# A change to a kernel

A Trainium2 kernel in raw Bass. Each change is traced through the code before it is run; then its result is given, and at the end why.

## The inputs

From the reference program:

~~~python
D_MODEL = 1024
BATCH = 1
SEQ = 2048
DEPTH = 1
POOL_WINDOWS = (2, 4, 8, 16)
POOL_GROUP = D_MODEL // 16
D_A = POOL_GROUP * len(POOL_WINDOWS)
N_HEADS = 8
HEAD_DIM = 64
D_B = N_HEADS * HEAD_DIM
Q_BLOCK = 128
SSM_GROUP = 16
D_C = D_MODEL // 4
SSM_GROUPS = D_C // SSM_GROUP
SSM_STATE = 64
DT_MIN = 0.001
DT_MAX = 0.1
DEEPNORM_ALPHA = (2.0 * DEPTH) ** 0.25
DEEPNORM_BETA = (8.0 * DEPTH) ** -0.25
LN_EPS = 1e-5
N_BRANCHES = 3
IN_SIZES = (D_A, D_A,
            D_B, D_B, D_B,
            N_HEADS,
            D_B,
            D_C, D_C,
            N_BRANCHES * D_MODEL)
IN_SPLITS = tuple(int(v) for v in np.cumsum(IN_SIZES)[:-1])
D_IN = int(sum(IN_SIZES))
F_OFFSET = D_A * 2 + D_B * 3
kernel_name = "hybrid_pool_fox_s5_gated_deepnorm"
~~~

The reference program's inputs, by name, type and shape:

~~~text
x: float32 [1, 2048, 1024]
w_in: float32 [1, 1024, 6152]
b_in: float32 [1, 6152]
pool_w: float32 [1, 4, 64, 64]
pool_scale: float32 [1, 256]
ssm_a_re: float32 [1, 16, 64]
ssm_a_im: float32 [1, 16, 64]
ssm_log_dt: float32 [1, 16]
ssm_b_re: float32 [1, 16, 64, 16]
ssm_b_im: float32 [1, 16, 64, 16]
ssm_c_re: float32 [1, 16, 16, 64]
ssm_c_im: float32 [1, 16, 16, 64]
ssm_d: float32 [1, 256]
w_glu: float32 [1, 256, 256]
b_glu: float32 [1, 256]
w_up_a: float32 [1, 256, 1024]
w_up_b: float32 [1, 512, 1024]
w_up_c: float32 [1, 256, 1024]
w_out: float32 [1, 1024, 1024]
ln_g: float32 [1, 1024]
ln_b: float32 [1, 1024]
~~~

## The kernel

This version passes the check below. Parts that the changes do not touch are left out, as marked.

~~~python
from contextlib import ExitStack
import numpy as np
import concourse.bass as bass
from concourse import mybir
F32 = mybir.dt.float32
F32R = mybir.dt.float32r
BF16 = mybir.dt.bfloat16
ACT = mybir.ActivationFunctionType
ALU = mybir.AluOpType
AX_X = mybir.AxisListType.X
P = 128
D = 1024
S = 2048
KT = D // P
HALF = S // 2
BANK = 512
NCH = HALF // BANK
# ... lines 18 to 23 left out
GROUPS, GC, STATES = 16, 16, 64
TAU = 8
CHUNKS = HALF // TAU
ALPHA = 2.0 ** 0.25
EPS = 1e-5
T_ZA, T_SIL, T_QKV, T_GATE = 2, 8, 12, 24
T_HALF = T_ZA + T_SIL + T_QKV
ZCF = D_C + HEADS
# ... lines 32 to 40 left out
def stage_project(nc, io, scr, ident, x_hi, x_lo, x_raw, w_hi, w_lo, w_raw):
    with ExitStack() as ctx:
        def sb(name, shape, dt=F32):
            return ctx.enter_context(nc.sbuf_tensor(name, shape, dt))
        def sem(name):
            return ctx.enter_context(nc.semaphore(name))
        wcf_hi = sb("wcf_hi", [P, KT, ZCF], F32R)
        wcf_lo, wcf_raw = low_with_raw(nc, ctx, "wcf_lo", [P, KT, ZCF])
        bias = sb("bias", [P, T_HALF])
        bcf = sb("bcf", [P, ZCF])
        sig = sb("sig", [P, HALF])
        zout = [sb(f"zout{i}", [P, HALF]) for i in range(2)]
        pool_u = [sb(f"pool_u{i}", [P, 16 + HALF]) for i in range(2)]
# ... lines 54 to 57 left out
        tmp = sb("tmp", [P, 2, 16 + HALF])
        pool_a, pool_b = tmp[:, 0, :], tmp[:, 1, :]
        zs = sb("zs", [P, GROUPS, TAU, GC])
        zs_flat = zs[:].rearrange("p g t h -> p (g t h)")
        zs_y = zs_flat.rearrange("p (t c) -> p t c", t=TAU)
        glu_v = zs_flat.rearrange("p (e t) -> p e t", e=2)
        u_sb = sb("u_sb", [P, GROUPS, CHUNKS])
        yT = u_sb[:].rearrange("p g c -> p (g c)").rearrange("p (j t) -> p j t", j=2)
        xs = sb("xs", [P, GROUPS, CHUNKS + 1])
        xw = sb("xw", [P, GROUPS, CHUNKS + 1])
        m_in = sb("m_in", [P, GROUPS, P])
        m_out = sb("m_out", [P, GROUPS, TAU + 1, GC])
        toep = sb("toep", [P, GROUPS, P])
        kern = xw[0:GC, :, 0:P]
        fcum = m_in[0:HEADS].rearrange("p g c -> p (g c)")
        bx, by, cx, cy, bb, bw = (sb(n, [P, GROUPS, GC]) for n in ("bx", "by", "cx", "cy", "bb", "bw"))
        dT = sb("dT", [GC, GROUPS])
        (are, aim, dt, mag, ang, rnd, red, sn, sh, den, abr, abi, nr, t0, t1, t2, t3, cr, ci) = (
            sb(n, [P, GROUPS]) for n in ("are", "aim", "dt", "mag", "ang", "rnd", "red", "sn", "sh", "den", "abr",
                                         "abi", "nr", "t0", "t1", "t2", "t3", "cr", "ci"))
        pw_r, pw_i, po_r, po_i = (sb(n, [P, GROUPS, TAU + 1]) for n in ("pw_r", "pw_i", "po_r", "po_i"))
        rv_r, rv_i = (sb(n, [P, GROUPS, TAU]) for n in ("rv_r", "rv_i"))
        q_r, q_i, q_s = (sb(n, [P, 7, GROUPS]) for n in ("q_r", "q_i", "q_s"))
# ... lines 81 to 83 left out
        zf = sb("zf", [P, 2, TAU, HEADS])
        zf_m = sb("zf_m", [P, 2, TAU, HEADS])
        one = sb("one", [HEADS, 1])
        tile_ps = [ctx.enter_context(nc.psum_tensor(f"tile_ps{i}", [P, HALF], F32)) for i in range(2)]
# ... lines 88 to 91 left out
        (x_split_hi, x_split, w_split_hi, w_split, cf_loaded, cf_split_hi, cf_split, consts, pool_w_zero, pool_w_in,
         tile_done, tile_out, sig_ready, aux_full, aux_free, pool_stored, glu_stored, dve_step, pool_step, act_step, dt_ready,
         arg_ready, mag_ready, ang_ready, sin_ready, coefs, in_table, out_table, kern_ready, toep_zero, toep_set,
         pooled, v_ready, scanned, glu_in, glu_sig, glu_out, yT_in, gelu_done, pool_out, f_arg, f_exp, f_ln,
         f_done, f_stored) = (
            sem(n) for n in (
                "x_split_hi", "x_split", "w_split_hi", "w_split", "cf_loaded", "cf_split_hi", "cf_split", "consts",
                "pool_w_zero", "pool_w_in", "tile_done", "tile_out", "sig_ready", "aux_full", "aux_free",
                "pool_stored", "glu_stored", "dve_step", "pool_step", "act_step", "dt_ready", "arg_ready", "mag_ready", "ang_ready",
                "sin_ready", "coefs", "in_table", "out_table", "kern_ready", "toep_zero", "toep_set", "pooled",
                "v_ready", "scanned", "glu_in", "glu_sig", "glu_out", "yT_in", "gelu_done", "pool_out", "f_arg",
# ... lines 103 to 110 stand in the diff
                 (are[0:64], io["a_re"]), (are[64:P], io["a_re"]), (aim[0:64], io["a_im"]), (aim[64:P], io["a_im"]),
                 (dt[:], io["log_dt"].partition_broadcast(P)),
                 (bx[0:64], io["b_re"]), (bx[64:P], io["b_im"]), (by[0:64], io["b_im"]), (by[64:P], io["b_re"]),
                 (cx[0:64], io["c_re"]), (cx[64:P], io["c_im"]), (cy[0:64], io["c_im"]), (cy[64:P], io["c_re"]),
                 (dT[:], io["d_skip"]), (pool_s[:], io["pool_scale"]), (pool_edge[:], io["pool_edge"]),
# ... lines 116 to 119 left out
        def _(sp):
            def load_w(row, n):
                sp.dma_start(w_raw[n % 2][:], row).then_inc(w_loaded[n % 2], 16)
            def store(dst, hf, u, n):
                sp.wait_ge(tile_out, n + 1)
                sp.dma_start(dst[:, hf * HALF:(hf + 1) * HALF], zout[u][:]).then_inc(z_stored[u], 16)
# ... lines 126 to 128 left out
            for hf in range(2):
                n0 = hf * T_HALF
                if hf == 0:
                    load_w(row(0), 0)
                else:
                    sp.wait_ge(tile_done, n0)
                for k in range(KT):
                    sp.dma_start(x_raw[:, k, :],
                                 io["xT"][k * P:(k + 1) * P, hf * HALF:(hf + 1) * HALF]).then_inc(x_loaded[k], 16)
                if hf == 0:
                    load_w(row(1), 1)
                    sp.dma_start(wcf_raw[:], io["w_cf"]).then_inc(cf_loaded, 16)
                for i in range(T_ZA):
                    sp.wait_ge(tile_done, n0 + i + 1)
                    load_w(row(i + 2), n0 + i + 2)
                with sp.Fori(0, T_SIL // 2) as i:
                    for u in range(2):
                        sp.wait_ge(tile_done, i * 2 + (n0 + T_ZA + u + 1))
                        load_w(w_rows[bass.ds(i * (2 * P) + (T_ZA + u + 2) * P, P)], u)
                        store(scr["silT"][bass.ds(i * (2 * P) + u * P, P)], hf, u, i * 2 + (n0 + T_ZA + u))
                with sp.Fori(0, T_QKV // 2 - 1) as i:
                    for u in range(2):
                        sp.wait_ge(tile_done, i * 2 + (n0 + T_ZA + T_SIL + u + 1))
                        load_w(w_rows[bass.ds(i * (2 * P) + (T_ZA + T_SIL + u + 2) * P, P)], u)
                        store(scr["qkvT"][bass.ds(i * (2 * P) + u * P, P)], hf, u, i * 2 + (n0 + T_ZA + T_SIL + u))
                for u in range(2):
                    n = n0 + T_HALF - 2 + u
                    sp.wait_ge(tile_done, n + 1)
                    load_w(row(u + hf * T_HALF), n + 2)
                    store(scr["qkvT"][(T_QKV - 2 + u) * P:(T_QKV - 1 + u) * P], hf, u, n)
            for u in range(2):
                sp.wait_ge(z_stored[u], 16 * (T_SIL + T_QKV))
                sp.wait_ge(w_loaded[u], 16 * (T_HALF + 1))
        @block.scalar
        def _(act):
            def split_w(par, loaded):
                act.wait_ge(w_loaded[par], loaded)
                act.activation(w_hi[par][:], w_raw[par][:], ACT.Copy).then_inc(w_split_hi, 1)
# ... lines 167 to 170 left out
            for dst, src in SMALL:
                act.dma_start(dst, src).then_inc(consts, 16)
            for hf in range(2):
                n0 = hf * T_HALF
                if hf == 0:
                    split_w(0, 16)
                    split_x(0, range(KT))
                    split_w(1, 16)
                    act.wait_ge(cf_loaded, 16)
                    act.activation(wcf_hi[:], wcf_raw[:], ACT.Copy).then_inc(cf_split_hi, 1)
                for i in range(T_ZA):
                    split_w(i, 8 * n0 + 32)
# ... lines 183 to 190 left out
                with act.Fori(0, T_SIL // 2) as i:
                    for u in range(2):
                        act.wait_ge(tile_done, i * 2 + (n0 + T_ZA + u + 1))
                        act.wait_ge(tile_out, i * 2 + (n0 + T_ZA + u))
                        act.activation(sig[:], tile_ps[u][:], ACT.Sigmoid,
                                       bias=bias[:, bass.ds(i * 2 + (T_ZA + u), 1)]).then_inc(sig_ready, 1)
                        split_w(u, i * 16 + (8 * n0 + 48))
                with act.Fori(0, T_QKV // 2 - 2) as i:
                    for u in range(2):
                        split_w(u, i * 16 + (8 * (n0 + T_SIL) + 48))
                if hf == 1:
                    act.wait_ge(f_arg, 1)
                    act.activation(zf[:], zf[:], ACT.Exp, scale=-1.0).then_inc(f_exp, 1)
                    act.wait_ge(f_exp, 1)
                    act.activation(zf[:], zf[:], ACT.Ln, bias=1.0).then_inc(f_ln, 1)
                for u in range(2):
                    split_w(u, 8 * (n0 + T_HALF))
                for j in range(2):
                    act.wait_ge(yT_in, 2 * (2 * hf + j + 1))
                    act.activation(yT[:, j, :], yT[:, j, :], ACT.Gelu_apprx_tanh).then_inc(gelu_done, 1)
                if hf == 0:
                    for u in range(2):
                        split_w(u, 8 * T_HALF + 16)
                    split_x(1, range(KT // 2))
                for e in range(2):
                    act.wait_ge(glu_in, 2 * (2 * hf + e + 1))
                    act.activation(glu_v[:, e, :], glu_v[:, e, :], ACT.Sigmoid).then_inc(glu_sig, 1)
                if hf == 0:
                    split_x(1, range(KT // 2, KT))
                else:
                    split_w(0, 16 * (T_HALF + 1))
        @block.vector
        def _(dve):
            step = [0]
            def link(ins):
                step[0] += 1
                ins.then_inc(dve_step, 1)
                dve.wait_ge(dve_step, step[0])
            def split_w(par, n):
                dve.wait_ge(w_split_hi, n + 1)
                dve.tensor_tensor(w_lo[par][:], w_raw[par][:], w_hi[par][:].bitcast(F32),
                                  ALU.subtract).then_inc(w_split, 1)
# ... lines 233 to 237 left out
            def bank(name, hf, i):
                n = uses[name, hf] + i
                dve.wait_ge(aux_full, n + 1)
                return aux_ps[n % 4]
# ... lines 242 to 271 left out
            def window_sums(hf):
                N = 16 + HALF
                for i in range(2):
                    u = pool_u[i]
                    dve.tensor_copy(carry[:, i, :], u[:, HALF:N])
# ... lines 277 to 283 left out
                        link(dve.tensor_tensor(pool_b[64:P, 16:32], pool_b[64:P, 16:32], pool_edge[64:P, i, :],
                                               ALU.mult))
                    dve.scalar_tensor_tensor(u[0:64, 16:N], pool_a[0:64, 16:N], 1.0 / WINDOWS[2 * i],
                                             u[0:64, 16:N], ALU.mult, ALU.subtract)
# ... lines 288 to 293 stand in the diff
                if hf == 0:
                    split_w(0, 0)
                    split_x(0, range(KT))
                    split_w(1, 1)
                    dve.wait_ge(cf_split_hi, 1)
# ... lines 299 to 305 stand in the diff
                        dve.wait_ge(pool_stored, 32)
                        dve.tensor_copy(pool_u[i][:, 0:16], carry[:, i, :])
                    dve.wait_ge(tile_done, n0 + i + 1)
# ... lines 309 to 314 stand in the diff
                        dve.wait_ge(glu_stored, 32)
                    dve.tensor_tensor(zs[:, :, t, :], ps[:, 0:D_C].rearrange("p (g h) -> p g h", g=GROUPS),
                                      bcf[:, 0:D_C].rearrange("p (g h) -> p g h", g=GROUPS), ALU.add)
                    dve.tensor_tensor(zf[:, hf, t, :], ps[:, D_C:ZCF], bcf[:, D_C:ZCF],
# ... lines 319 to 324 stand in the diff
                        dve.wait_ge(z_stored[u], i * 16 + 8 * hf * (T_SIL + T_QKV))
                    dve.wait_ge(sig_ready, i * 2 + (hf * T_SIL + u + 1))
                    dve.scalar_tensor_tensor(zout[u][:], tile_ps[u][:], bias[:, bass.ds(i * 2 + (T_ZA + u), 1)],
                                             sig[:], ALU.add, ALU.mult).then_inc(tile_out, 1)
                    split_w(u, i * 2 + (n0 + T_ZA + u + 2))
                if hf == 0:
                    for u in range(2):
                        gated(0, u, first=True)
# ... lines 333 to 335 left out
                if hf == 0:
                    for i in range(4):
                        ps = bank("in_table", 0, i)
                        dve.tensor_copy(m_in[:, 4 * i:4 * i + 4, :].rearrange("p g c -> p (g c)"),
                                        ps[:]).then_inc(aux_free, 1)
                    for i in range(4):
                        ps = bank("kern", 0, i)
                        dve.tensor_copy(kern[:, 4 * i:4 * i + 4, :], ps[0:GC, :].rearrange("p (g c) -> p g c", g=4)
                                        ).then_inc(aux_free, 1)
                    link(dve.tensor_tensor(bb[0:GC, :, :], ident[0:GC, 0:GC].unsqueeze(1).broadcast_to([GC, GROUPS, GC]),
                                           dT[:].unsqueeze(2).broadcast_to([GC, GROUPS, GC]), ALU.mult))
                    dve.wait_ge(aux_free, uses["pool", 0])
                    dve.tensor_tensor(kern[:, :, 0:GC], kern[:, :, 0:GC], bb[0:GC, :, :], ALU.add
                                      ).then_inc(kern_ready, 1)
                for i in range(4):
# ... lines 351 to 373 stand in the diff
                    dve.nop().then_inc(f_arg, 1)
                with dve.Fori(0, T_QKV // 2 - 2) as i:
                    for u in range(2):
                        dve.wait_ge(tile_done, i * 2 + (n0 + T_ZA + T_SIL + u + 1))
                        dve.wait_ge(z_stored[u], i * 16 + 8 * (hf * (T_SIL + T_QKV) + T_SIL))
                        dve.tensor_scalar(zout[u][:], tile_ps[u][:], bias[:, bass.ds(i * 2 + (T_ZA + T_SIL + u), 1)],
                                          None, ALU.add).then_inc(tile_out, 1)
                        split_w(u, i * 2 + (n0 + T_ZA + T_SIL + u + 2))
                def tile_from_end(back):
                    u = back % 2
                    n = n0 + T_HALF - back
                    dve.wait_ge(tile_done, n + 1)
                    dve.wait_ge(z_stored[u], 8 * (hf + 1) * (T_SIL + T_QKV) - 16 * ((back + 1) // 2))
                    dve.tensor_scalar(zout[u][:], tile_ps[u][:], bias[:, T_HALF - back:T_HALF - back + 1],
                                      None, ALU.add).then_inc(tile_out, 1)
                    if hf == 0 or back > 1:
                        split_w(u, n + 2)
                def glu_combine():
                    for i in range(4):
                        ps = bank("glu", hf, i)
                        dve.tensor_scalar(glu_v[:, i // 2, (i % 2) * BANK:(i % 2 + 1) * BANK], ps[:],
                                          glu_b[:, i // 2:i // 2 + 1], None, ALU.add).then_inc(glu_in, 1)
                        dve.wait_ge(glu_in, 4 * hf + i + 1)
                        dve.nop().then_inc(aux_free, 1)
                    for e in range(2):
# ... lines 399 to 404 stand in the diff
                    for i in range(4):
                        ps = bank("forget", 1, i)
                        dst = fcum[:, (i // 2) * HALF:(i // 2 + 1) * HALF].rearrange("p (c t) -> p t c", t=TAU)
                        ins = dve.tensor_copy(dst[:, 4 * (i % 2):4 * (i % 2) + 4, :],
                                              ps[0:HEADS, :].rearrange("p (t c) -> p t c", t=4)).then_inc(aux_free, 1)
                    dve.wait_ge(aux_free, uses["y", 1])
                    dve.tensor_tensor_scan(fcum, one[:].broadcast_to([HEADS, S]), fcum, 0.0, ALU.mult,
                                           ALU.add).then_inc(f_done, 1)
                for i in range(4):
                    ps = bank("y", hf, i)
                    dst = zs_y[:, :, 64 * i:64 * i + 64].rearrange("p t (g h) -> p g t h", g=4)
                    dve.tensor_copy(dst, ps[:].rearrange("p (g t h) -> p g t h", g=4, t=TAU)).then_inc(aux_free, 1)
# ... lines 417 to 423 stand in the diff
                    dve.tensor_copy(dst, ps[:].rearrange("p (t c) -> p t c", t=4)).then_inc(yT_in, 1)
# ... lines 425 to 431 stand in the diff
                    split_x(1, range(KT // 2, KT))
                else:
                    glu_combine()
                    tile_from_end(2)
                    tile_from_end(1)
        @block.tensor
        def _(pe):
            def open_bank(name, hf, i):
                n = uses[name, hf] + i
                if n >= 4:
                    pe.wait_ge(aux_free, n - 3)
                return aux_ps[n % 4]
            def project(par, n, hf=None):
                pe.wait_ge(w_split, n + 1)
                for k in range(KT):
                    if hf is not None:
                        pe.wait_ge(x_split, hf * KT + k + 1)
                    for j, (w, x) in enumerate(((w_hi, x_hi), (w_lo, x_hi), (w_hi, x_lo))):
                        for c in range(NCH):
                            last = pe.matmul(tile_ps[par][:, c * BANK:(c + 1) * BANK], w[par][:, k, :],
# ... lines 452 to 464 stand in the diff
                    for k in range(KT):
                        for j, (x, w) in enumerate(((x_hi, wcf_hi), (x_hi, wcf_lo), (x_lo, wcf_hi))):
# ... lines 467 to 472 stand in the diff
                        project(u, i * 2 + (n0 + T_ZA + u))
                if hf == 0:
                    pe.wait_ge(in_table, 1)
                    for i in range(4):
                        ps = open_bank("in_table", 0, i)
                        for g in range(4):
                            last = pe.transpose(ps[:, g * P:(g + 1) * P], xs[:, 4 * i + g, 0:P], ident[:])
                        last.then_inc(aux_full, 1)
                    pe.wait_ge(out_table, 1)
                    for i in range(4):
                        ps = open_bank("kern", 0, i)
                        for g in range(4):
                            last = pe.matmul(ps[0:GC, g * P:(g + 1) * P], bb[:, 4 * i + g, :],
                                             m_out[:, 4 * i + g, 0:TAU, :], start=True, stop=True)
                        last.then_inc(aux_full, 1)
                    pe.wait_ge(pool_w_in, 64)
                pe.wait_ge(pooled, hf + 1)
                for i in range(4):
# ... lines 491 to 509 stand in the diff
                        project(u, i * 2 + (n0 + T_ZA + T_SIL + u))
                def tile_from_end(back):
                    pe.wait_ge(tile_out, n0 + T_HALF - back - 1)
                    project(back % 2, n0 + T_HALF - back)
                def glu():
                    pe.wait_ge(gelu_done, 2 * (hf + 1))
                    for i in range(4):
                        ps = open_bank("glu", hf, i)
                        e, c = i // 2, i % 2
                        for j in range(2):
                            last = pe.matmul(ps[:], glu_w[:, j, e * P:(e + 1) * P], yT[:, j, c * BANK:(c + 1) * BANK],
# ... lines 521 to 526 stand in the diff
                        ps = open_bank("forget", 1, i)
                        for t in range(4):
                            last = pe.transpose(ps[0:HEADS, t * P:(t + 1) * P], zf_m[:, i // 2, 4 * (i % 2) + t, :],
                                                ident[:])
                        last.then_inc(aux_full, 1)
                pe.wait_ge(scanned, hf + 1)
                pe.wait_ge(toep_set, 16 * TAU)
                for i in range(4):
                    ps = open_bank("y", hf, i)
                    for g in range(4):
                        pe.matmul(ps[:, g * P:(g + 1) * P], xs[:, 4 * i + g, 0:CHUNKS], m_out[:, 4 * i + g, 1:, :],
                                  start=True, stop=False)
# ... lines 539 to 545 stand in the diff
                    for t in range(4):
# ... lines 547 to 555 stand in the diff
                    tile_from_end(1)
        @block.gpsimd
        def _(pool):
            step = [0]
            def link(ins):
                step[0] += 1
                ins.then_inc(pool_step, 1)
                pool.wait_ge(pool_step, step[0])
# ... lines 564 to 568 left out
            def tables():
# ... lines 570 to 573 left out
                for k in range(TAU):
# ... lines 575 to 585 left out
                ts(q_r[:, 0, :], pw_r[:, :, TAU], 1.0, None, ALU.mult)
                link(ts(q_i[:, 0, :], pw_i[:, :, TAU], 1.0, None, ALU.mult))
# ... lines 588 to 595 left out
                for t in range(TAU):
                    ts(rv_r[:, :, t], pw_r[:, :, TAU - 1 - t], 1.0, None, ALU.mult)
                    ts(rv_i[:, :, t], pw_i[:, :, TAU - 1 - t], sgn[:, 0:1], None, ALU.mult)
# ... lines 599 to 601 left out
                r = cr[:].unsqueeze(2).broadcast_to([P, GROUPS, GC])
                i = t0[:].unsqueeze(2).broadcast_to([P, GROUPS, GC])
                h0, h1 = xw[:, :, 0:GC], xw[:, :, GC:2 * GC]
# ... lines 605 to 610 left out
                win = xs[:, :, 0:P].rearrange("p g (t h) -> p g t h", t=TAU)
                part = xw[:, :, 0:P].rearrange("p g (t h) -> p g t h", t=TAU)
                tt(win, over_h(rv_r[:], TAU), over_t(bb[:], TAU), ALU.mult)
                link(tt(part, over_h(rv_i[:], TAU), over_t(bw[:], TAU), ALU.mult))
                tt(win, win, part, ALU.add).then_inc(in_table, 1)
                pool.wait_ge(in_table, 1)
                for g in range(0, GROUPS, 8):
                    g8 = slice(g, g + 8)
                    part = xw[:].rearrange("p g c -> p (g c)")[:, 0:8 * 9 * GC].rearrange(
                        "p (g t h) -> p g t h", g=8, t=TAU + 1)
                    tt(m_out[:, g8], over_h(po_r[:, g8], TAU + 1), over_t(cx[:, g8], TAU + 1), ALU.mult)
# ... lines 622 to 630 stand in the diff
                tt(t[0], xs[:, :, src], r, ALU.mult)
                tt(t[1], xw[:, :, src], i, ALU.mult)
                tt(t[2], xw[:, :, src], r, ALU.mult)
                link(tt(t[3], xs[:, :, src], i, ALU.mult))
                tt(xs[:, :, dst], xs[:, :, dst], t[0], ALU.add)
                link(tt(xw[:, :, dst], xw[:, :, dst], t[2], ALU.add))
                tt(xs[:, :, dst], xs[:, :, dst], t[1], ALU.add)
# ... lines 638 to 643 stand in the diff
            pool.memset(toep[:], 0.0).then_inc(toep_zero, 1)
            pool.memset(pool_w[:], 0.0).then_inc(pool_w_zero, 1)
            pool.wait_ge(pool_w_zero, 1)
            for w in range(4):
                a = 64 * (w % 2)
                pool.dma_start(pool_w[a:a + 64, w // 2, a:a + 64], io["pool_w"][w]).then_inc(pool_w_in, 16)
            for hf in range(2):
                now = slice(hf * HALF, (hf + 1) * HALF)
                if hf == 0:
                    tables()
                    pool.wait_ge(kern_ready, 1)
                    pool.wait_ge(toep_zero, 1)
# ... lines 656 to 676 stand in the diff
                    pool.wait_ge(glu_out, 2 * hf + e + 1)
                    store_mix(D_C + D_B + e * P, now, glu_v[:, e, :], glu_stored)
            pool.wait_ge(pool_stored, 64)
            pool.wait_ge(glu_stored, 64)
            pool.wait_ge(f_stored, 16)
# ... lines 682 to 694 left out
        before, done = done, done + counts[s]
# ... lines 696 to 708 left out
def stage_attend(nc, io, scr, ident, ident_b, mask, x_hi, x_lo, x_raw, gw_hi, gw_lo, gw_raw):
    fill_counts, fill_ends, w_splits = fill_plan()
    with ExitStack() as ctx:
        def sb(name, shape, dt=F32):
            return ctx.enter_context(nc.sbuf_tensor(name, shape, dt))
        def sem(name):
            return ctx.enter_context(nc.semaphore(name))
# ... lines 716 to 749 left out
        def pieces(t):
            n0 = sum(-(-(a + 1) // 4) for a in range(t))
            keys = (t + 1) * P
            return [(n0 + j, j * BANK, min(BANK, keys - j * BANK)) for j in range(-(-keys // BANK))]
# ... lines 754 to 757 left out
        def _(sp):
# ... lines 759 to 761 left out
            def store(row, now, m2, c):
                sp.wait_ge(g_ready, m2 + (NCH + 1))
                sp.dma_start(scr["gateT"][bass.ds(row, P), now + c * BANK:now + (c + 1) * BANK],
# ... lines 765 to 767 left out
            sp.dma_start(g_bias[:], io["b_tiles"][:, T_HALF:T_HALF + T_GATE]).then_inc(gb_loaded, 16)
            for u in range(2):
                sp.sem_inc(gw_loaded[u], 16)
            for phase in range(2):
                now = (1 - phase) * HALF
                m0 = phase * T_GATE
                if phase == 1:
                    for k in range(KT):
                        sp.dma_start(x_raw[:, k, :],
                                     io["xT"][k * P:(k + 1) * P, 0:HALF]).then_inc(x2_loaded[k], 16)
                with sp.Fori(0, T_GATE // 2 - 1) as i:
                    for u in range(2):
                        for c in range(NCH):
                            store(i * (2 * P) + u * P, now, i * 4 + (m0 * 2 + 2 * u + c), c)
                        sp.wait_ge(g_done, i * 4 + (m0 * 2 + 2 * u + 2))
                        load_w(i * (2 * P) + (T_HALF + u + 2) * P, u)
                for u in range(2):
                    for c in range(NCH):
                        store((T_GATE - 2 + u) * P, now, (m0 + T_GATE - 2 + u) * 2 + c, c)
                    if phase == 0 or u == 0:
                        sp.wait_ge(g_done, (m0 + T_GATE - 1 + u) * 2)
                        load_w((T_HALF + u) * P, u)
# ... lines 790 to 792 left out
        def _(pool):
            def load_kq(q_row):
                for half in (slice(0, HD), slice(HD, P)):
# ... lines 796 to 825 left out
        def _(act):
            def split_w(at, j):
                act.wait_ge(gw_loaded[j % 2], at(G_TILES * 8, 16 * (j // 2 + 1)))
                act.activation(gw_hi[j % 2][:], gw_raw[j % 2][:], ACT.Copy).then_inc(gw_split_hi, 1)
            def gates(at, in_phase, slot):
                for j in w_splits[slot]:
                    split_w(at, j)
# ... lines 833 to 881 left out
        def _(dve):
            def split_w(at, j):
                dve.wait_ge(gw_split_hi, at(G_TILES, j + 1))
                dve.tensor_tensor(gw_lo[j % 2][:], gw_raw[j % 2][:], gw_hi[j % 2][:].bitcast(F32),
                                  ALU.subtract).then_inc(gw_split, 1)
# ... lines 887 to 913 left out
            def body(at, in_phase):
# ... lines 915 to 925 left out
                for j in w_splits["start"]:
                    split_w(at, j)
                dve.wait_ge(f_loaded, at(16, 16))
                logits(at, 0)
                for t in range(Q_TILES):
                    if t + 1 < Q_TILES:
                        logits(at, t + 1)
                    for j in w_splits[t, 0]:
                        split_w(at, j)
# ... lines 935 to 939 left out
                    for n, k0, keys in pieces(t):
                        dve.wait_ge(t_hi, at(PT_USES, n + 3))
                        part = (slice(None), slice(k0 // P, (k0 + keys) // P), slice((t % 2) * P, (t % 2 + 1) * P))
                        dve.tensor_tensor(pt_lo[part], t_ps[n % 2][:, 0:keys].rearrange("p (k q) -> p k q", q=P),
                                          pt_hi[part].bitcast(F32), ALU.subtract).then_inc(t_lo, 1)
                for j in w_splits["end"]:
                    split_w(at, j)
# ... lines 947 to 949 left out
        def _(pe):
# ... lines 951 to 962 left out
            def turn(at, t, fill):
                pe.wait_ge(p_ready, at(Q_TILES, t + 1))
                for j, (n, k0, keys) in enumerate(pieces(t)):
# ... lines 966 to 968 left out
                    for a in range(keys // P):
                        last = pe.transpose(t_ps[n % 2][:, a * P:(a + 1) * P],
                                            s_sb[t % 2][:, k0 + a * P:k0 + (a + 1) * P], ident[:])
                    last.then_inc(t_full, 1)
            def values(at, p):
# ... lines 974 to 977 left out
                for k in range(last_key + 1):
                    q = slice(P, 2 * P) if k == last_key else slice(0, 2 * P)
# ... lines 980 to 984 left out
                for a in range(2):
                    last = pe.transpose(o_ps[0:HD, 1, a * P:(a + 1) * P],
                                        row_inv[:, 2 * p + a:2 * p + a + 1].broadcast_to([P, HD]), ident[:])
                last.then_inc(o_full, 1)
            pe.sem_inc(g_ready, NCH)
            for phase in range(2):
                with pe.Fori(0, PHASE_HEADS) as i:
# ... lines 992 to 1013 left out
                    for b in range(2):
                        for t in range(8):
                            k = 8 * b + t
                            last = pe.transpose(t_ps[b][:, t * HD:(t + 1) * HD], vT[:, k * P:(k + 1) * P],
                                                ident[0:HD, 0:HD])
# ... lines 1019 to 1037 left out
def stage_merge(nc, io, scr, out):
    with ExitStack() as ctx:
        def sb(name, shape, dt=F32):
            return ctx.enter_context(nc.sbuf_tensor(name, shape, dt))
        def sem(name):
            return ctx.enter_context(nc.semaphore(name))
# ... lines 1044 to 1078 left out
        def _(sp):
            def load_mix(b):
                for g in range(2):
                    for dst, src in ((mix[g], scr["mixT"]), (sil[g], scr["silT"])):
                        rows = src[g * 4 * P:(g + 1) * 4 * P].rearrange("(k p) t -> p k t", p=P)
                        sp.dma_start(dst[:], rows[:, :, bass.ds(b * BLOCK, BLOCK)]).then_inc(mix_loaded[g], 16)
# ... lines 1085 to 1100 left out
            def body(b, first, last):
# ... lines 1102 to 1112 left out
        def _(act):
# ... lines 1114 to 1126 left out
            def body(b, first, last):
                for d in range(KT):
                    if first:
# ... lines 1130 to 1145 left out
        def _(dve):
            def low(dst, src, hi, done):
                dve.tensor_tensor(dst, src, hi.bitcast(F32), ALU.subtract).then_inc(done, 1)
# ... lines 1149 to 1196 left out
            def body(b, first, last):
                if not first:
                    residual(b - 1, 1)
                for d in range(KT):
                    if first:
# ... lines 1202 to 1209 left out
                    if not first and d == 3:
                        moments(b - 1, 1)
                    if not first and d == 5:
# ... lines 1213 to 1234 left out
        def _(pe):
            def body(b, first, last):
                pe.wait_ge(y_split, b * 2 + 2)
                for d in range(KT):
                    if first:
                        pe.wait_ge(wu_split, d + 1)
                    if not first or d >= 2:
# ... lines 1242 to 1248 left out
                if not first:
                    pe.wait_ge(h_sum, b * 2)
                for m in range(2):
                    tok = slice(m * P, (m + 1) * P)
                    for k in range(KT):
                        if m == 0:
                            pe.wait_ge(m_split, b * KT + (k + 1))
                            if first:
# ... lines 1257 to 1265 left out
        def _(pool):
# ... lines 1267 to 1278 left out
            def body(b, first, last):
# ... lines 1280 to 1287 left out
def prelude(nc, ident, ident_b, mask):
    with nc.semaphore("made") as made, nc.Block() as block:
        @block.gpsimd
        def _(pool):
            pool.memset(ident[:], 0.0).then_inc(made, 1)
# ... lines 1293 to 1295 left out
            for m in (ident, ident_b):
# ... lines 1297 to 1301 left out
def hybrid_trunk(nc, io, out, stages=3):
    scr = {n: nc.dram_tensor(n, shape, F32, kind="Internal").ap() for n, shape in SCRATCH.items()}
    with ExitStack() as ctx:
        ident = ctx.enter_context(nc.sbuf_tensor("ident", [P, P], F32))
        mask = ctx.enter_context(nc.sbuf_tensor("mask", [P, P], BF16))
        ident_b = ctx.enter_context(nc.sbuf_tensor("ident_b", [P, P], BF16))
        prelude(nc, ident, ident_b, mask)
        with ExitStack() as x_ctx:
            x_hi = x_ctx.enter_context(nc.sbuf_tensor("x_hi", [P, KT, HALF], F32R))
# ... lines 1311 to 1318 left out
def lay_out(inputs):
# ... lines 1320 to 1323 left out
    cf = np.concatenate([zc, zf])
# ... lines 1325 to 1358 left out
~~~

## The check

Each version is built for the chip and then run in the instruction-level simulator with its race detector on. The run must end, and the outputs must be finite and agree with the reference within bounds. A version can fail by a data race, a semaphore race, a deadlock, NaN or inf, wrong values, a read of memory that it has not written, or a refusal by the build. The simulator fills memory that was never written with NaN and refuses most reads of bytes that still belong to an earlier tile. The race detector takes semaphore waits and drains, with what follows from them, as order. Queue order serves between TensorE's matmuls and transposes, except in the row-tile case below; on another engine it does not order a compute instruction's write after an earlier compute instruction's read, whatever the distance. It also counts as data races, when nothing orders them, two engines on one PSUM bank and 32-partition quadrant, reads included; two matmuls from different row tiles of one tiling mode into one bank and quadrant; and two Pool instructions in which different Q7 cores both read or both write the same 16 partitions, the cores being counted from each operand's start partition. A wait on an engine's compute instruction covers its earlier compute instructions. Most reads of SBUF or PSUM bytes last written under another tensor's name are refused, padding included.

## Change 1, to the kernel above

~~~diff
--- before.py
+++ after.py
@@ -103,8 +103,9 @@
                 "f_exp", "f_ln", "f_done", "f_stored"))
         uses, at = {}, 0
         for hf in range(2):
-            for name, n in (("cf", TAU), ("in_table", 4 * (1 - hf)), ("kern", 4 * (1 - hf)), ("pool", 4), ("u", 4),
-                            ("v", 4), ("forget", 4 * hf), ("y", 4), ("yT", 4), ("glu", 4)):
+            first = (("in_table", 4), ("kern", 4), ("pool", 4), ("u", 4), ("v", 4))
+            second = (("u", 4), ("v", 4), ("pool", 4), ("forget", 4))
+            for name, n in (("cf", TAU), *(second if hf else first), ("y", 4), ("yT", 4), ("glu", 4)):
                 uses[name, hf] = at
                 at += n
         SMALL = [(bias[:], io["b_tiles"][:, 0:T_HALF]), (bcf[:], io["b_cf"].partition_broadcast(P)),
@@ -288,6 +289,24 @@
                     link(dve.scalar_tensor_tensor(u[64:P, 16:N], pool_b[64:P, 16:N], 1.0 / WINDOWS[2 * i + 1],
                                                   u[64:P, 16:N], ALU.mult, ALU.subtract))
                 dve.nop().then_inc(pooled, 1)
+            def state_inputs(hf):
+                for i in range(4):
+                    ps = bank("u", hf, i)
+                    dve.tensor_copy(u_sb[:, 4 * i:4 * i + 4, :].rearrange("p g c -> p (g c)"), ps[:]
+                                    ).then_inc(aux_free, 1)
+                if hf == 0:
+                    dve.wait_ge(toep_set, 16 * TAU)
+                    dve.memset(xs[:, :, 0:1], 0.0)
+                    link(dve.memset(xw[:, :, 0:1], 0.0))
+                for i in range(4):
+                    ps = bank("v", hf, i)
+                    src = ps[:].rearrange("p (g c) -> p g c", g=4)
+                    g4 = slice(4 * i, 4 * i + 4)
+                    dve.tensor_copy(xs[:, g4, 1:CHUNKS + 1], src)
+                    dve.tensor_copy(xw[0:64, g4, 1:CHUNKS + 1], src[64:P])
+                    dve.tensor_copy(xw[64:P, g4, 1:CHUNKS + 1], src[0:64]).then_inc(aux_free, 1)
+                dve.wait_ge(aux_free, uses["v", hf] + 4)
+                dve.nop().then_inc(v_ready, 1)
             dve.memset(one[:], 1.0)
             for hf in range(2):
                 n0 = hf * T_HALF
@@ -299,7 +318,7 @@
                     dve.tensor_tensor(wcf_lo[:], wcf_raw[:], wcf_hi[:].bitcast(F32),
                                       ALU.subtract).then_inc(cf_split, 1)
                     dve.wait_ge(consts, n_consts)
-                for i in range(T_ZA):
+                def pooling_input(i):
                     if hf == 0:
                         dve.memset(pool_u[i][:, 0:16], 0.0)
                     else:
@@ -309,6 +328,9 @@
                     dve.tensor_scalar(pool_u[i][:, 16:16 + HALF], tile_ps[i][:], bias[:, i:i + 1], None,
                                       ALU.add).then_inc(tile_out, 1)
                     split_w(i, n0 + i + 2)
+                pooling_input(0)
+                if hf == 0:
+                    pooling_input(1)
                 for t in range(TAU):
                     ps = bank("cf", hf, t)
                     if hf == 1 and t == 0:
@@ -319,6 +341,9 @@
                                       ALU.add).then_inc(aux_free, 1)
                 if hf == 0:
                     discretise()
+                else:
+                    pooling_input(1)
+                    state_inputs(1)
                 window_sums(hf)
                 def gated(i, u, first=False):
                     if not first:
@@ -351,23 +376,8 @@
                     ps = bank("pool", hf, i)
                     dve.tensor_scalar(pool_u[i // 2][:, 16 + (i % 2) * BANK:16 + (i % 2 + 1) * BANK], ps[:], pool_s[:, i // 2:i // 2 + 1], None,
                                       ALU.mult).then_inc(aux_free, 1)
-                for i in range(4):
-                    ps = bank("u", hf, i)
-                    dve.tensor_copy(u_sb[:, 4 * i:4 * i + 4, :].rearrange("p g c -> p (g c)"), ps[:]
-                                    ).then_inc(aux_free, 1)
-                if hf == 0:
-                    dve.wait_ge(toep_set, 16 * TAU)
-                    dve.memset(xs[:, :, 0:1], 0.0)
-                    link(dve.memset(xw[:, :, 0:1], 0.0))
-                for i in range(4):
-                    ps = bank("v", hf, i)
-                    src = ps[:].rearrange("p (g c) -> p g c", g=4)
-                    g4 = slice(4 * i, 4 * i + 4)
-                    dve.tensor_copy(xs[:, g4, 1:CHUNKS + 1], src)
-                    dve.tensor_copy(xw[0:64, g4, 1:CHUNKS + 1], src[64:P])
-                    dve.tensor_copy(xw[64:P, g4, 1:CHUNKS + 1], src[0:64]).then_inc(aux_free, 1)
-                dve.wait_ge(aux_free, uses["v", hf] + 4)
-                dve.nop().then_inc(v_ready, 1)
+                if hf == 0:
+                    state_inputs(0)
                 if hf == 1:
                     dve.tensor_scalar(zf_m[:], zf[:], 0.0, None, ALU.min)
                     link(dve.scalar_tensor_tensor(zf[:], zf[:], -1.0, zf[:], ALU.mult, ALU.max))
@@ -399,6 +409,8 @@
                         dve.wait_ge(glu_sig, 2 * hf + e + 1)
                         dve.tensor_tensor(glu_v[:, e, :], glu_v[:, e, :], yT[:, e, :], ALU.mult).then_inc(glu_out, 1)
                 tile_from_end(4)
+                if hf == 0:
+                    tile_from_end(3)
                 if hf == 1:
                     dve.wait_ge(f_ln, 1)
                     dve.tensor_tensor(zf_m[:], zf_m[:], zf[:], ALU.subtract).then_inc(f_arg, 1)
@@ -417,7 +429,9 @@
                 if hf == 0:
                     dve.tensor_copy(xs[:, :, 0], xs[:, :, CHUNKS])
                     dve.tensor_copy(xw[:, :, 0], xw[:, :, CHUNKS])
-                tile_from_end(3)
+                    tile_from_end(2)
+                else:
+                    tile_from_end(3)
                 for i in range(4):
                     ps = bank("yT", hf, i)
                     dst = yT[:, i // 2, :].rearrange("p (c t) -> p t c", t=TAU)[:, 4 * (i % 2):4 * (i % 2) + 4, :]
@@ -425,7 +439,6 @@
                     dve.wait_ge(yT_in, 4 * hf + i + 1)
                     dve.nop().then_inc(aux_free, 1)
                 if hf == 0:
-                    tile_from_end(2)
                     tile_from_end(1)
                     split_x(1, range(KT // 2))
                     glu_combine()
@@ -452,13 +465,27 @@
                                              x[:, k, c * BANK:(c + 1) * BANK], start=(k == 0 and j == 0),
                                              stop=(k == KT - 1 and j == 2))
                 last.then_inc(tile_done, 1)
+            def state_inputs(hf):
+                for i in range(4):
+                    ps = open_bank("u", hf, i)
+                    for g in range(4):
+                        last = pe.transpose(ps[:, g * P:(g + 1) * P],
+                                            zs[:, 4 * i + g].rearrange("p t h -> p (t h)"), ident[:])
+                    last.then_inc(aux_full, 1)
+                pe.wait_ge(aux_free, uses["u", hf] + 4)
+                for i in range(4):
+                    ps = open_bank("v", hf, i)
+                    for g in range(4):
+                        last = pe.matmul(ps[:, g * P:(g + 1) * P], m_in[:, 4 * i + g, :], u_sb[:, 4 * i + g, :],
+                                         start=True, stop=True)
+                    last.then_inc(aux_full, 1)
             for hf in range(2):
                 n0 = hf * T_HALF
-                for i in range(T_ZA):
-                    if hf == 1:
-                        pe.wait_ge(tile_out, n0 + i - 1)
-                    project(i, n0 + i, hf if i == 0 else None)
-                if hf == 0:
+                if hf == 1:
+                    pe.wait_ge(tile_out, n0 - 1)
+                project(0, n0, hf)
+                if hf == 0:
+                    project(1, 1)
                     pe.wait_ge(cf_split, 1)
                 for t in range(TAU):
                     ps = open_bank("cf", hf, t)
@@ -467,6 +494,10 @@
                             last = pe.matmul(ps[:, 0:ZCF], x[:, k, t:HALF:TAU], w[:, k, :],
                                              start=(k == 0 and j == 0), stop=(k == KT - 1 and j == 2))
                     last.then_inc(aux_full, 1)
+                if hf == 1:
+                    pe.wait_ge(tile_out, n0)
+                    project(1, n0 + 1)
+                    state_inputs(1)
                 with pe.Fori(0, T_SIL // 2) as i:
                     for u in range(2):
                         pe.wait_ge(tile_out, i * 2 + (n0 + T_ZA + u - 1))
@@ -491,19 +522,8 @@
                     ps = open_bank("pool", hf, i)
                     pe.matmul(ps[:], pool_w[:, i // 2, :], pool_u[i // 2][:, 16 + (i % 2) * BANK:16 + (i % 2 + 1) * BANK],
                               start=True, stop=True).then_inc(aux_full, 1)
-                for i in range(4):
-                    ps = open_bank("u", hf, i)
-                    for g in range(4):
-                        last = pe.transpose(ps[:, g * P:(g + 1) * P],
-                                            zs[:, 4 * i + g].rearrange("p t h -> p (t h)"), ident[:])
-                    last.then_inc(aux_full, 1)
-                pe.wait_ge(aux_free, uses["u", hf] + 4)
-                for i in range(4):
-                    ps = open_bank("v", hf, i)
-                    for g in range(4):
-                        last = pe.matmul(ps[:, g * P:(g + 1) * P], m_in[:, 4 * i + g, :], u_sb[:, 4 * i + g, :],
-                                         start=True, stop=True)
-                    last.then_inc(aux_full, 1)
+                if hf == 0:
+                    state_inputs(0)
                 with pe.Fori(0, T_QKV // 2 - 2) as i:
                     for u in range(2):
                         pe.wait_ge(tile_out, i * 2 + (n0 + T_ZA + T_SIL + u - 1))
@@ -521,6 +541,8 @@
                                              start=(j == 0), stop=(j == 1))
                         last.then_inc(aux_full, 1)
                 tile_from_end(4)
+                if hf == 0:
+                    tile_from_end(3)
                 if hf == 1:
                     pe.wait_ge(f_arg, 2)
                     for i in range(4):
@@ -539,7 +561,7 @@
                         last = pe.matmul(ps[:, g * P:(g + 1) * P], u_sb[:, 4 * i + g, :], toep[:, 4 * i + g, :],
                                          start=False, stop=True)
                     last.then_inc(aux_full, 1)
-                tile_from_end(3)
+                tile_from_end(2 + hf)
                 pe.wait_ge(aux_free, uses["y", hf] + 4)
                 for i in range(4):
                     ps = open_bank("yT", hf, i)
@@ -547,9 +569,8 @@
                         last = pe.transpose(ps[:, t * P:(t + 1) * P],
                                             zs_y[:, 4 * (i % 2) + t, (i // 2) * P:(i // 2 + 1) * P], ident[:])
                     last.then_inc(aux_full, 1)
-                tile_from_end(2)
-                if hf == 0:
-                    tile_from_end(1)
+                tile_from_end(1 + hf)
+                if hf == 0:
                     glu()
                 else:
                     glu()
@@ -622,9 +643,10 @@
                     link(tt(part, over_h(po_i[:, g8], TAU + 1), over_t(cy[:, g8], TAU + 1), ALU.mult))
                     link(tt(m_out[:, g8], m_out[:, g8], part, ALU.add))
                 pool.nop().then_inc(out_table, 1)
-            def combine(j, dst, src, n):
-                t = [zs_flat[:, 0:GROUPS * n], zs_flat[:, 1024:1024 + GROUPS * n],
-                     tmp[:, 0, 0:GROUPS * n], tmp[:, 1, 0:GROUPS * n]]
+            def combine(hf, j, dst, src, n):
+                cf = wcf_raw[:].rearrange("p k c -> p (k c)")
+                other = (cf[:, 0:HALF], cf[:, HALF:2 * HALF]) if hf else (tmp[:, 0, :], tmp[:, 1, :])
+                t = [a[:, 0:GROUPS * n] for a in (zs_flat[:, 0:HALF], zs_flat[:, HALF:2 * HALF], *other)]
                 t = [a.rearrange("p (g n) -> p g n", g=GROUPS) for a in t]
                 r = q_r[:, j, :].unsqueeze(2).broadcast_to([P, GROUPS, n])
                 i = q_s[:, j, :].unsqueeze(2).broadcast_to([P, GROUPS, n])
@@ -638,6 +660,10 @@
                 link(tt(xw[:, :, dst], xw[:, :, dst], t[3], ALU.subtract))
             def store_mix(row0, now, src, done):
                 pool.dma_start(scr["mixT"][row0:row0 + P, now], src).then_inc(done, 16)
+            def store_pooled(now, hf):
+                pool.wait_ge(aux_free, uses["pool", hf] + 4)
+                for i in range(2):
+                    store_mix(i * P, now, pool_u[i][:, 16:], pool_stored)
             for rows, c, v in ((slice(0, 64), 0, -1.0), (slice(64, P), 0, 1.0), (slice(0, 64), 1, 1.0),
                                (slice(64, P), 1, -1.0)):
                 link(pool.memset(sgn[rows, c:c + 1], v))
@@ -656,21 +682,21 @@
                     for s in range(TAU):
                         pool.dma_start(toep[GC * s:GC * (s + 1), :, GC * s:P],
                                        kern[:, :, 0:P - GC * s]).then_inc(toep_set, 16)
-                pool.wait_ge(aux_free, uses["pool", hf] + 4)
-                for i in range(2):
-                    store_mix(i * P, now, pool_u[i][:, 16:], pool_stored)
+                if hf == 0:
+                    store_pooled(now, 0)
                 pool.wait_ge(v_ready, hf + 1)
-                combine(0, slice(1, 2), slice(0, 1), 1)
+                combine(hf, 0, slice(1, 2), slice(0, 1), 1)
                 for j in range(7):
                     d = 1 << j
-                    combine(j, slice(2 * d, CHUNKS + 1, 2 * d), slice(d, CHUNKS + 1 - d, 2 * d), CHUNKS // (2 * d))
+                    combine(hf, j, slice(2 * d, CHUNKS + 1, 2 * d), slice(d, CHUNKS + 1 - d, 2 * d), CHUNKS // (2 * d))
                 for j in reversed(range(6)):
                     d = 1 << j
                     n = CHUNKS // (2 * d) - 1
-                    combine(j, slice(3 * d, 3 * d + 2 * d * (n - 1) + 1, 2 * d),
+                    combine(hf, j, slice(3 * d, 3 * d + 2 * d * (n - 1) + 1, 2 * d),
                             slice(2 * d, 2 * d + 2 * d * (n - 1) + 1, 2 * d), n)
                 pool.nop().then_inc(scanned, 1)
                 if hf == 1:
+                    store_pooled(now, 1)
                     pool.wait_ge(f_done, 1)
                     pool.dma_start(scr["fcum"], fcum).then_inc(f_stored, 16)
                 for e in range(2):
~~~

### Trace

1. Hunks in order.
 - `uses`: bank numbering for hf=1 becomes cf, u, v, pool, forget, y, yT, glu; hf=0 keeps cf, in_table, kern, pool, u, v, y, yT, glu.
 - DVE `state_inputs`: moved u/v evacuation into `u_sb`, `xs`, `xw`, with `v_ready`.
 - DVE `pooling_input`: the T_ZA loop is split; in hf=1 tile 1 follows cf, then `state_inputs(1)` runs before `window_sums(1)`.
 - DVE middle: the old u/v block becomes `state_inputs(0)` for hf=0 only.
 - DVE tail: hf=0 runs tiles from the end as 4, 3, y, 2, yT, 1; hf=1 keeps 4, forget, y, 3, yT, glu, 2, 1.
 - PE: matching moves.
 - Pool: `combine` takes `hf` and uses `wcf_raw` as scratch in hf=1; `store_pooled` follows the scan in hf=1.

2. Bank numbers. PE hf=1 opens cf (8), u, v, then pool after the silu loop, forget, y, yT, glu. DVE drains in the same order. PE hf=0 opens cf, in_table, kern, pool, u, v, y, yT, glu, as numbered. hf=0 holds 8+4·8 = 40 banks, so hf=1 has cf at 40, u at 48, v at 52, pool at 56, forget at 60, y at 64. `dve.wait_ge(aux_free, uses["y", 1])` asks for 64, which the fourth forget copy supplies. Each bank gives exactly one `aux_free`, always from DVE; the v bank's is on the third copy. The counts agree.

3. Scratch in hf=1. Is `wcf_raw` large enough, and free? It has KT·ZCF = 8·(256+8) = 2112 elements per partition, and slices 0:1024 and 1024:2048 fit. The largest n is 64, so GROUPS·n = 1024. `low_with_raw` is not printed, so the bytes may be shared with `wcf_lo`. The last readers of `wcf_lo` are the hf=1 cf matmuls, which raise `aux_full`; DVE drains those banks, and only later does `dve.nop().then_inc(v_ready, 1)` release Pool's `pool.wait_ge(v_ready, hf + 1)`. The temporaries are written and read under the one name `wcf_raw`. The operands are SBUF only, which Pool may use. This scratch is ordered by `v_ready`.

4. `zs_flat` as scratch and `u_sb` rewritten in hf=1. The u transposes read `zs`, and `v_ready` follows their banks, so Pool overwrites later. `u_sb` shares bytes with `yT`, which DVE read in `glu_combine` of hf=0. Before its first hf=1 `zs` write, DVE does `dve.wait_ge(glu_stored, 32)`; those stores follow `pool.wait_ge(glu_out, 2 * hf + e + 1)`, so both yT reads have completed. PE's glu reads of yT are behind `aux_full`. That order holds.

5. `xs`/`xw` in hf=1. DVE's carry copies `xs[:, :, 0] <- xs[:, :, CHUNKS]` in hf=0 read a column that `state_inputs(1)` rewrites. The later `dve.wait_ge(yT_in, 4 * hf + i + 1)` waits on a later DVE instruction and so covers them. PE's y reads of `xs` precede the y banks' `aux_full`. Nothing remains open here.

6. Projection order entering hf=1. n0 = T_HALF = 2+8+12 = 22. PE waits `tile_out` 21 for tile 22 (bank set 0 was last used by tile 20), then runs cf, then waits `tile_out` 22 for tile 23 (set 1 was last used by tile 21). Both values come from DVE's hf=0 tail. The weights of tiles 22 and 23 need `w_split` 23 and 24, which DVE gives through `split_w(u, n + 2)` in that tail. The split calls in the tail therefore have to be run by hand.

7. The tail of hf=0 on DVE. After the qkv loop, tiles 0 to 17 are done.
 - `tile_from_end(4)`: u=0, n=18, `split_w(0, 20)` waits `w_split_hi >= 21`.
 - `tile_from_end(3)`: u=1, n=19, `split_w(1, 21)` waits `w_split_hi >= 22`.
 - the y copies, and the carry copies.
 - `tile_from_end(2)`: u=0, n=20, and with hf=0 `split_w(0, 22)` runs `dve.wait_ge(w_split_hi, n + 1)`, which asks for 23.
 - only then come the yT copies with `.then_inc(yT_in, 1)`.

8. When does ACT give `w_split_hi` its 23rd increment? Each ACT `split_w` adds one. hf=0: `split_w(0, 16)` and `split_w(1, 16)` give 2; the T_ZA loop reaches 4; `act.Fori(0, T_SIL // 2)`, 4 trips of 2, reaches 12; `act.Fori(0, T_QKV // 2 - 2)`, 4 trips of 2, reaches 20; `for u in range(2): split_w(u, 8 * (n0 + T_HALF))` reaches 22. ACT lines 183 to 190 are left out. Could they hold another split? The load thresholds say no: the silu loop starts at 48, the third load of each parity (tiles 4, 5), directly after 32 (tiles 2, 3), and the last pair asks 8·22 = 176, the 11th load (tiles 20, 21). The count is contiguous at 22.

9. ACT's next lines are `act.wait_ge(yT_in, 2 * (2 * hf + j + 1))`, asking 2 and then 4, with the two Gelu activations. Only after both does `if hf == 0: for u in range(2): split_w(u, 8 * T_HALF + 16)` run; 192 is the 12th load, tile 22. So increment 23 stands behind `yT_in` 4 on ACT's in-order queue.

10. Can anything else raise `yT_in`? Its only printed increment is DVE's yT copy, behind DVE's blocked wait. Does any other code raise `w_split_hi`? `x_split_hi` and `cf_split_hi` are separate semaphores; `act.activation(w_hi[par][:], ...)` is the only source. The diff has no ACT hunk. DVE waits for ACT's 23rd split; ACT waits for DVE's second yT copy. PE itself can go on to the yT transposes, but DVE never evacuates them. In the old order `tile_from_end(2)` stood after the yT loop, so DVE had raised `yT_in` to 4 before asking for 23.

11. Is the new third-from-end placement sound? It needs 22, which ACT reaches before its Gelu waits, and SP loads tile 21 after `tile_done` 20 without any need of yT. That half of the move does no harm; only the second-from-end tile is blocked. The hf=1 tail keeps its order, and there `split_w(0, n + 2)` of tile 2 still follows yT.

12. `store_pooled(now, 1)` after the scan: it waits `aux_free` 60, and `pool_u` has no later writer in hf=1. The pool banks on DVE do not need the scan, so no cycle arises there.

13. Weighing. The scratch, bank and ordering moves hold. The hf=0 tail holds a two-engine cycle on every schedule: DVE in `tile_from_end(2)` on `w_split_hi >= 23`, and ACT on `yT_in >= 2`. The forecast is a deadlock in the first half, before any output exists.

Verdict before the run: it deadlocks (chance of passing: 3 in 100).

### Result

The version deadlocked.

~~~text
DeadlockException: Deadlock detected!
simulate(): machine quiescent with 19 timeline(s) still parked — deadlock:
  core 0 I-196: parked on SemWait { wait: SyncWait { sync_type: semaphore, id: 124, ant_name: Some("tile_out"), wait_mode: sem_ge_imm, wait_value: Some(22), wait_reg: None }, receive_overhead_ns: 0 }
  core 0 I-2043: parked on SemWait { wait: SyncWait { sync_type: semaphore, id: 151, ant_name: Some("gelu_done"), wait_mode: sem_ge_imm, wait_value: Some(2), wait_reg: None }, receive_overhead_ns: 12 }
  core 0 I-3279: parked on SemWait { wait: SyncWait { sync_type: semaphore, id: 149, ant_name: Some("glu_out"), wait_mode: sem_ge_imm, wait_value: Some(1), wait_reg: None }, receive_overhead_ns: 8 }
  core 0 I-432: parked on SemWait { wait: SyncWait { sync_type: semaphore, id: 150, ant_name: Some("yT_in"), wait_mode: sem_ge_imm, wait_value: Some(2), wait_reg: None }, receive_overhead_ns: 8 }
[cut]
~~~

## Trying a fix

Steps 7 to 10 found the cycle: `yT_in` 2 is ACT's wait, `gelu_done` 2 PE's, `glu_out` 1 Pool's, `tile_out` 22 SP's; DVE's entry is cut. Only `split_w(0, 22)` must follow yT. Separately, hf=1 `zs` transposes need `aux_free` 48; `open_bank` asks 45.

~~~diff
--- before.py
+++ after.py
@@ -397,5 +397,5 @@
                     dve.tensor_scalar(zout[u][:], tile_ps[u][:], bias[:, T_HALF - back:T_HALF - back + 1],
                                       None, ALU.add).then_inc(tile_out, 1)
-                    if hf == 0 or back > 1:
+                    if back != 2 - hf:
                         split_w(u, n + 2)
                 def glu_combine():
@@ -440,4 +440,5 @@
                     dve.nop().then_inc(aux_free, 1)
                 if hf == 0:
+                    split_w(0, T_HALF)
                     tile_from_end(1)
                     split_x(1, range(KT // 2))
@@ -498,4 +499,5 @@
                     pe.wait_ge(tile_out, n0)
                     project(1, n0 + 1)
+                    pe.wait_ge(aux_free, uses["u", 1])
                     state_inputs(1)
                 with pe.Fori(0, T_SIL // 2) as i:
~~~

DVE now raises `yT_in` to 4 before asking `w_split_hi` for 23, so ACT can finish Gelu and split tile 22; the order of `w_split` is kept. The deadlock hid a race: PE could transpose `zs` before the last three cf drains. The added wait for 48 closes it without a cycle, since those drains need only the cf banks already issued. Another lost ordering, or a left-out line, remains the risk. Chance of passing: 85 in 100.

The patched version passed the check.

The run confirms the patch as a whole, not each hunk, and not on a chip. It cures the cycle; tile 22's low split loses its place ahead of the yT copies, while tile 20's evacuation keeps its own.

"Only `split_w(0, 22)` must follow yT" is false: `split_w(1, 23)` asks for 24, also behind the Gelu. "need only the cf banks" is false: the drains also follow `pool_stored` and `glu_stored` waits.

## Why change 1 failed

A wait ahead of an increment on one in-order queue may not depend on that increment. The order comes from the code's waits and, for ACT and DVE queues being strict FIFO, from the Trainium skill's PSUM page. The old tail kept it by placing tile 20 after yT. A chip would hang too.

Second rule: a bank wait orders PSUM reuse, not every SBUF operand; formerly `pooled` covered `zs`.

The trace in hindsight. Steps 7 to 10 decided it. Step 8 inferred the left-out ACT lines from load thresholds; the result supports that count.

Step 13 is false in "The scratch, bank and ordering moves hold". The first hf=1 u bank is number 48, so `open_bank` waits only for the fifth cf drain, while the transpose reads all eight `t` of `zs`. Nothing between asks for more: `tile_out` 22 and `w_split` 24 come from the first half. For `zs`, step 4 tested only the overwriting. No run showed that race by itself; the patched version closes it with `pe.wait_ge(aux_free, uses["u", 1])`.

To carry over. When a block is moved ahead of another on one engine, count the increments its waits need and see whether the producer's queue blocks first on the block it overtook. Also list the waits that the moved block used to follow, such as `pooled`, and find what now orders its reads.
